# A change to a kernel

A Trainium2 kernel in raw Bass. Each change is traced through the code before it is run; then its result is given, and at the end why.

## The inputs

From the reference program:

~~~python
D_MODEL = 1024
BATCH = 1
SEQ = 256
DEPTH = 1
N_META = 16
GDN_HEADS = 8
GDN_DK = 128
GDN_DV = 128
CONV_WIDTH = 4
CHUNK = 64
ATT_HEADS = 8
ATT_KV_HEADS = 2
ATT_HD = 128
ATT_GROUP = ATT_HEADS // ATT_KV_HEADS
IDX_HEADS = 8
IDX_HD = 64
TOPK_MAX = 256
Q_BLOCK = 128
ROPE_THETA = 10000.0
D_FF = 4 * D_MODEL
EPS = 1e-6
GDN_QK_W = GDN_HEADS * GDN_DK
GDN_V_W = GDN_HEADS * GDN_DV
ATT_Q_W = ATT_HEADS * ATT_HD
ATT_KV_W = ATT_KV_HEADS * ATT_HD
SPLITS = (GDN_QK_W, GDN_QK_W, GDN_V_W, GDN_V_W, GDN_HEADS, GDN_HEADS,
          ATT_Q_W, ATT_KV_W, ATT_KV_W, IDX_HEADS * IDX_HD, IDX_HD, IDX_HEADS,
          D_MODEL, D_MODEL)
N_IN = sum(SPLITS)
GRID_W = 64
CTX_LEN = 256
N_HEADS = 8
HEAD_DIM = D_MODEL // 16
QK_W = N_HEADS * 2 * HEAD_DIM
V_W = N_HEADS * 2 * HEAD_DIM
ATTN_SCALE = HEAD_DIM ** -0.5
ROT_FREQS = HEAD_DIM // 4
ROPE_BASE = 10000.0
LAMBDA_STD = 0.1
F_GROUPS = 4
F_GROUP_DIM = D_MODEL // 8
F_W = F_GROUPS * F_GROUP_DIM
Q_OFF = 0
K_OFF = Q_OFF + QK_W
def setup_inputs(seed=0):
    out = dict(first_inputs(seed))
    for name, value in second_inputs(seed + 1).items():
        if name != "x":
            out[name + "_2"] = value
    return out
def setup_inputs(seed=0):
    import zlib
    import numpy as np
    out = dict(_drawn_inputs(seed))
    spreads = {}
    factors = {'gdn_norm': 3.819,
     'post_mix_norm': 3.606,
     'pre_mlp_norm': 4.044,
     'post_mlp_norm': 4.626,
     'ctx_2': 3.254,
     'b_mod_2': 4.923,
     'norm1_g_2': 8.0,
     'norm2_g_2': 8.0,
     'lam_q1_2': 64.0,
     'lam_k1_2': 8.0,
     'lam_q2_2': 8.0,
     'lam_k2_2': 7.838,
     'subln_g_2': 44.262,
     'b_router_group_2': 8.0,
     'b_router_expert_2': 25.706,
     'final_g_2': 23.389}
    for name, (base, spread) in spreads.items():
        noise = np.random.default_rng([zlib.crc32(name.encode()), seed]).standard_normal(out[name].shape)
        drawn = base * np.exp(spread * noise) if base else spread * noise
        out[name] = __import__('jax').numpy.asarray(drawn.astype(out[name].dtype))
    for name, factor in factors.items():
        out[name] = (out[name] * factor).astype(out[name].dtype)
    return out
~~~

## The kernel

This version passes the check below. Parts that the changes do not touch are left out, as marked.

~~~python
import math
from contextlib import ExitStack
import concourse.bass as bass
import numpy as np
from concourse import mybir
D = 1024
KT = D // 128
META = 16
SEQ = 256
T = META + SEQ
H = 8
CH = 128
NCH = SEQ // CH
NSYS = H * NCH
LEVELS = 7
META_LEVELS = 4
# ... lines 17 to 27 left out
CAP = 64
# ... lines 29 to 32 left out
MOD_TILES = 6 * D // 128
MOD_UNITS = MOD_TILES // 2
# ... lines 35 to 40 left out
C1, C1_W = _layout([("ident", 128), ("ones", 128), ("eps", 1), ("upper", 128), ("rot_att", 128), ("rot_idx", 128),
# ... lines 42 to 46 left out
SM, SM_W = _layout([("g_pre_mix", KT), ("g_post_mix", KT), ("g_pre_mlp", KT), ("g_post_mlp", KT),
                    ("g_n1", KT), ("g_n2", KT), ("g_final", KT), ("conv", 24 * 4), ("gdn_norm", 1),
                    ("subln", 1), ("b_mod", MOD_TILES), ("c", KT * 2), ("dt_bias", H), ("a_log", H),
                    ("b_router", 20)])
# ... lines 51 to 59 stand in the diff
        order += [("gate_a", u), ("bg", u)]
# ... lines 61 to 75 stand in the diff
ORDER = weight_order()
FIRST_EXPERT = ORDER.index(("e_up", 0))
BASE = FIRST_EXPERT // SLOTS
assert len(ORDER) % SLOTS == 0 and FIRST_EXPERT % SLOTS == 0
class Steps:
# ... lines 81 to 85 left out
    def settle(self):
        self.eng.wait_ge(self.sem, self.n)
# ... lines 88 to 91 left out
        self.at, self.full_when, self.free_when = {}, {}, {}
# ... lines 93 to 96 left out
        before = self.freed[bank]
# ... lines 98 to 104 left out
        self.full_when[name] = (self.full[bank], self.filled[bank])
        return self.full[bank]
def build(nc, stream, h_in, ctx_in, c1_in, c2_in, sm_in, ws_in, wr_in, lam_in, out):
    f32 = mybir.dt.float32
    ALU, ACT, AX = mybir.AluOpType, mybir.ActivationFunctionType, mybir.AxisListType.X
    mul, add, sub = ALU.mult, ALU.add, ALU.subtract
    top = ExitStack()
    with top:
        def sb(stack, name, *shape):
            return stack.enter_context(nc.sbuf_tensor(name, list(shape), f32))
        def sem(name):
            return top.enter_context(nc.semaphore(name))
        ring = sb(top, "ring", 128, SLOTS, KT * UNIT_COLS)
        c1 = sb(top, "c1", 128, C1_W)
        sm = sb(top, "sm", 128, SM_W)
        hT = sb(top, "hT", 128, KT, SEQ)
        modT = sb(top, "modT", 128, MOD_TILES, 2)
        silu_c = sb(top, "silu_c", 128, KT, 2)
        a1 = sb(top, "a1", 128, KT, 2)
        a2 = sb(top, "a2", 128, KT)
        rB = sb(top, "rB", 128, T)
        root = sb(top, "root", 128, T)
# ... lines 127 to 131 left out
        def small(name):
            a, w = SM[name]
            return sm[:, a:a + w]
        ident, ones, upper, eps = cst("ident"), cst("ones"), cst("upper"), cst("eps")
        with ExitStack() as mixer:
# ... lines 137 to 139 left out
            with ExitStack() as m:
# ... lines 141 to 148 left out
                low = sb(m, "low", 128, NSYS, 128)
                masked = sb(m, "masked", 128, 2, 512)
                prod = sb(m, "prod", 128, 2, 512)
                state = sb(m, "state", 128, 2, H * 128)
                scr = sb(m, "scr", 128, 2, 1024)
                metas = sb(m, "metas", 128, 10, 128)
# ... lines 155 to 157 left out
            with ExitStack() as m:
# ... lines 159 to 177 left out
                y_dsa = sb(m, "y_dsa", 128, H, SEQ)
        with ExitStack() as rest:
# ... lines 180 to 187 left out
            with ExitStack() as m:
# ... lines 189 to 196 left out
                heads = sb(m, "heads", 128, H, SEQ)
# ... lines 198 to 203 left out
            with ExitStack() as m:
# ... lines 205 to 207 left out
                h2tok = sb(m, "h2tok", 128, 2, D)
                rt = sb(m, "rt", 128, 24, 32)
                slot_of = sb(m, "slot_of", 128, 2, 2)
                gate_of = sb(m, "gate_of", 128, 2, 2)
# ... lines 212 to 218 stand in the diff
                ysT = sb(m, "ysT", 128, KT * 128)
# ... lines 220 to 225 left out
        psum = [top.enter_context(nc.psum_tensor(f"bank{b}", [128, 512], f32)) for b in range(8)]
        banks = Banks([sem(f"bank_full{b}") for b in range(8)], [sem(f"bank_free{b}") for b in range(8)])
# ... lines 228 to 234 left out
        act_step, dve_step, out_stored = sem("act_step"), sem("dve_step"), sem("out_stored")
        block = top.enter_context(nc.Block())
        def full(eng, name):
            eng.wait_ge(*banks.full_when[name])
# ... lines 239 to 241 left out
        def emptied(eng, name, but=0):
            eng.wait_ge(banks.free[banks.at[name]], banks.free_when[name] - but)
        sq_ready = sem("sq_ready")
        silu_ready = sem("silu_ready")
# ... lines 246 to 256 left out
        masked_ready = sem("masked_ready")
# ... lines 258 to 283 left out
        xg_full = [sem(f"xg_full{j}") for j in range(2)]
        xg_ready = [sem(f"xg_ready{j}") for j in range(2)]
# ... lines 286 to 293 left out
        LEVEL_ITEMS = [(l, g) for l in range(LEVELS) for g in (4, 0, 1, 2, 3) if g < 4 or l < META_LEVELS]
# ... lines 295 to 318 left out
        ATT = [(qt, h) for qt in range(2) for h in range(H)]
# ... lines 320 to 332 left out
        def _(pe):
# ... lines 334 to 342 left out
            def take(name, drains=1, bank=None):
                b, before = banks.take(name, drains, bank)
                if before:
                    pe.wait_ge(banks.free[b], before)
                return psum[b]
            def done(name, ins):
                ins.then_inc(banks.fill(name), 1)
            def group(dst, pairs):
                for i, (lhs, rhs) in enumerate(pairs):
                    last = nc.tensor.matmul(dst, lhs, rhs, start=(i == 0), stop=(i == len(pairs) - 1))
                return last
# ... lines 354 to 368 left out
            def mod_unit(u):
                tiles_of_unit("mod", u, silu_c, 2, [("mod", u)])
            def feature_sum(name, src, n, drains=1):
                dst = take(name, drains)
                done(name, group(dst[:, 0:n], [(ones, src[:, k, :]) for k in range(KT)]))
# ... lines 374 to 382 stand in the diff
            dst = take("gba", 2)
            for g, a in enumerate((0, META, META + CH)):
                last = group(dst[:, g * 16:(g + 1) * 16], [(nT[:, k, a:a + 128], gba[:, k, :]) for k in range(KT)])
# ... lines 386 to 389 left out
            for i in range(12):
                n = T if i < 8 else 512
# ... lines 392 to 399 stand in the diff
                last = nc.tensor.matmul(dst[:, ci * 8:(ci + 1) * 8], upper, tok[:, 3, (1 + ci) * 8:(2 + ci) * 8], start=True, stop=True)
# ... lines 401 to 426 left out
            def level_p(n):
                l, g = LEVEL_ITEMS[n]
                pe.wait_ge(masked_ready, n + 1)
# ... lines 430 to 436 left out
            def level_q(n):
# ... lines 438 to 449 left out
                done(("QT", n), last)
            for n in range(len(LEVEL_ITEMS)):
# ... lines 452 to 461 stand in the diff
            emptied(pe, ("QT", LEVEL_ITEMS.index((META_LEVELS - 1, 4))))
            done("meta_v", nc.tensor.matmul(dst[:, 0:128], metas[:, 9, :], metas[:, 7, :], start=True, stop=True))
# ... lines 464 to 555 left out
            def att_logits(n):
                qt, h = ATT[n]
                dst = take(("lg", n))
                done(("lg", n), nc.tensor.matmul(dst[:, 0:nkeys(qt)], aq[:, h, qt * 128:(qt + 1) * 128],
                                                 ak[:, h // 4, 0:nkeys(qt)], start=True, stop=True))
# ... lines 561 to 567 left out
            def att_values(n):
                qt, h = ATT[n]
                emptied(pe, ("pt", n))
                dst = take(("ao", n), 1)
# ... lines 572 to 584 stand in the diff
                    emptied(pe, ("ao", len(ATT) - 1))
                tiles_of_unit("bd", u, y_dsa, SEQ, [("bd", u)])
# ... lines 587 to 598 stand in the diff
            pe.wait_ge(sq_ready, 17)
            feature_sum("ss_ctx", sq, CTX)
            pe.wait_ge(up_ready, 16)
            for cp in range(4):
                dst = take(("down", cp))
                for kg in range(4):
                    s, cnt = unit("down", cp * 4 + kg)
                    for j in range(2):
                        for k in range(KT):
                            last = nc.tensor.matmul(dst[:, j * SEQ:(j + 1) * SEQ], by_k(s)[:, k, j * 128:(j + 1) * 128],
                                                    up[:, kg * KT + k, :], start=(kg == 0 and j == 0 and k == 0),
# ... lines 610 to 624 stand in the diff
                tiles_of_unit("q2", u, lat, SEQ, [("q2", u)])
# ... lines 626 to 648 left out
            def scores2(n):
                qt, h = ATT[n]
                for i in range(2):
                    dst = take(("s2", n, i), 2)
                    done(("s2", n, i), nc.tensor.matmul(dst[:, :], q2[64 * i:64 * i + 64, h, qt * 128:(qt + 1) * 128],
                                                        k2[64 * i:64 * i + 64, h, :], start=True, stop=True))
            def transpose2(n):
                pe.wait_ge(prob_ready, len(ATT) + n + 1)
# ... lines 657 to 660 left out
            def values2(n):
                qt, h = ATT[n]
                emptied(pe, ("at2", n))
                dst = take(("o2", n))
                done(("o2", n), group(dst[:, 0:128], [(v2[:, i, h * 128:(h + 1) * 128], aT[:, n % 2, i * 128:(i + 1) * 128]) for i in range(4)]))
# ... lines 666 to 672 left out
            def dft_tokens(g):
                emptied(pe, ("z", g))
                dst = take(("four", g))
# ... lines 676 to 692 stand in the diff
                done(("hss", j), nc.tensor.matmul(dst[:, :], ones, sq1[:, 2 * j:2 * j + 2, :], start=True, stop=True))
            def four_out(u):
# ... lines 695 to 703 left out
                else:
                    done(("fo", u), last)
            four_slot = [None]
# ... lines 707 to 712 stand in the diff
                tiles_of_unit("gate2f", u, lat, SEQ, [("gate2f", u)])
                if u % 2 == 0:
                    four_slot[0] = unit("fo", u // 2)
                four_out(u)
            pe.wait_ge(merged2_ready, 4)
            for u in range(4):
# ... lines 719 to 724 stand in the diff
            for qt in range(2):
                last = group(dst[:, qt * 20:(qt + 1) * 20], [(h2[:, k, qt * 128:(qt + 1) * 128], wr[:, k, :]) for k in range(KT)])
# ... lines 727 to 738 left out
            done("rank", group(dst[:, 32:48], [(ones, m0), (ones, m1)]))
            for b in range(8):
                pe.wait_ge(banks.free[b], banks.freed[b])
# ... lines 742 to 763 stand in the diff
                        for t in range(2):
                            a = (2 * q + t) * CAP
                            last = group(psum[2 + j][:, a:a + CAP], [(w[:, k, t * 128:(t + 1) * 128], x[:, k, :]) for k in range(KT)])
# ... lines 767 to 781 left out
                for ft in range(KT):
                    if ft % 4 == 0:
                        pe.wait_ge(ysT_ready, 2 * n + (1 + ft // 4))
# ... lines 785 to 793 left out
        def _(sp):
            sp.dma_start(qc[:, :, :], h_in).then_inc(h_loaded, 16)
            sp.dma_start(sm[:, :], sm_in).then_inc(sm_loaded, 16)
            sp.dma_start(c1[:, :], c1_in).then_inc(c1_loaded, 16)
# ... lines 798 to 823 left out
        def _(pool):
            pool.dma_start(ws[:, :], ws_in).then_inc(ws_loaded, 16)
# ... lines 826 to 831 stand in the diff
        @block.scalar
        def _(act):
            step = Steps(act, act_step)
            A = nc.scalar.activation
            def evac(name, dst, width, scale=1.0):
                src = full(act, name)[0:dst.shape[0], 0:width]
                if len(dst.shape) == 3:
                    src = src.rearrange("p (a b) -> p a b", b=dst.shape[2])
                A(dst, src, ACT.Copy, scale=scale).then_inc(free(name), 1)
            def evac_mod(u):
                evac(("mod", u), modT[:, 2 * u:2 * u + 2, :], 4)
            def rms_root(name, n, dst, width=D):
                A(dst, full(act, name)[:, 0:n], ACT.Sqrt, bias=eps, scale=1.0 / width).then_inc(free(name), 1)
            act.wait_ge(sm_loaded, 16)
            A(a1[:, :, :], small("c").rearrange("p (k n) -> p k n", n=2), ACT.Sigmoid).then_inc(sig_ready, 1)
            act.wait_ge(h_loaded, 16)
# ... lines 848 to 855 stand in the diff
            for t in range(24):
                kind, j = CONV_TILES[t]
                emptied(act, (kind, j))
                if t >= 2:
                    act.wait_ge(silu_ready, t)
                A(scr[:, t % 2, 0:T], conv_dst(t), ACT.Sigmoid).then_inc(sig_ready, 1)
            act.wait_ge(silu_ready, 25)
            for i in range(13):
                if i < 12:
# ... lines 865 to 867 left out
                    if i >= 2:
                        act.wait_ge(*banks.full_when[("l2", i - 2)])
                    A(dst if i < 8 else dst.rearrange("p (a b) -> p a b", b=SEQ), src, ACT.Square).then_inc(sq_ready, 1)
                if i >= 1:
                    j = i - 1
                    n = T if j < 8 else 512
# ... lines 874 to 881 stand in the diff
            step.settle()
# ... lines 883 to 885 left out
            A(metas[:, 4, :], metas[:, 4, :], ACT.Exp).then_inc(meta_exp_ready, 1)
            for h in range(H + 1):
                if h < H:
                    act.wait_ge(decay_arg_ready, h + 1)
                    A(scr[:, h % 2, 256:512], full(act, ("GB", h))[:, 0:256], ACT.Exp).then_inc(free(("GB", h)), 1)
# ... lines 891 to 901 left out
            for n, (l, g) in enumerate(LEVEL_ITEMS):
                w = 512 if g < 4 else 128
# ... lines 904 to 912 stand in the diff
            for ci in range(NCH):
                for hg in range(2):
                    evac(("vn", ci, hg), scr[:, hg, 512:1024], 512)
                for hg in range(2):
                    evac(("o", ci, hg), y_gdn[:, hg * 4:hg * 4 + 4, ci * 128:(ci + 1) * 128], 512)
            for u in range(4):
                A(inv[:, 4 * u:4 * u + 4, :], full(act, ("gz", u))[:, :].rearrange("p (a b) -> p a b", b=128), ACT.Sigmoid).then_inc(sig_ready, 1)
                act.wait_ge(sig_ready, 26 + u)
                A(k_tail[:, 4 * u:4 * u + 4, :], full(act, ("gz", u))[:, :].rearrange("p (a b) -> p a b", b=128), ACT.Copy).then_inc(free(("gz", u)), 1)
            emptied(act, ("o", NCH - 1, 1))
            A(low[:, :, :], y_gdn[:, :, :].rearrange("p h (c s) -> p (h c) s", s=128), ACT.Square).then_inc(sq_ready, 1)
# ... lines 924 to 940 left out
            for u in range(4):
# ... lines 942 to 948 stand in the diff
                    if n >= 2:
# ... lines 950 to 957 stand in the diff
                        act.wait_ge(*banks.full_when[("ao", k - 2)])
# ... lines 959 to 967 stand in the diff
                A(gate[:, u % 2, :], full(act, ("gate_b", u))[:, :], ACT.Sigmoid).then_inc(free(("gate_b", u)), 1)
            for u in range(4):
                bank = full(act, ("wo", u))[:, :].rearrange("p (a b) -> p a b", b=SEQ)
                ins = A(sq[:, 2 * u:2 * u + 2, :], bank, ACT.Square)
# ... lines 972 to 983 stand in the diff
            act.wait_ge(nM_ready, 1)
            A(sq[:, :, :], ctxT[:, :, :], ACT.Square).then_inc(sq_ready, 1)
            rms_root("ss_ctx", CTX, root[:, 0:CTX])
            for cp in range(4):
                bank = full(act, ("down", cp))[:, :].rearrange("p (a b) -> p a b", b=SEQ)
                ins = A(sq[:, 2 * cp:2 * cp + 2, :], bank, ACT.Square)
# ... lines 990 to 1003 stand in the diff
                evac(("k2", 2 * u), k2[:, 2 * u, :], 512)
                evac(("k2", 2 * u + 1), k2[:, 2 * u + 1, :], 512)
            for u in range(4):
                for tp in range(2):
# ... lines 1008 to 1014 stand in the diff
                        act.wait_ge(*banks.full_when[("at2", n - 2)])
# ... lines 1016 to 1033 stand in the diff
                rms_root(("hss", j), 512, q2[:, 2 * j:2 * j + 2, :].rearrange("p a b -> p (a b)"), 128)
            for u in range(4):
# ... lines 1036 to 1045 stand in the diff
            A(rflat(180, 2), rflat(180, 2), ACT.Exp).then_inc(rexp_ready, 1)
            for qt in range(2):
                for i in range(2):
                    evac(("ht", qt, i), h2tok[:, qt, i * 512:(i + 1) * 512], 512)
            def expert_pass(pair, n):
                act.wait_ge(spread_full, n + 1)
# ... lines 1052 to 1058 stand in the diff
                for j in range(2):
                    act.wait_ge((unit_used, unit_used2)[j][5], n + ((BASE + 1) if j == 0 else 1))
                    A(ys[:, :, j * CAP:(j + 1) * CAP], psum[j][:, :].rearrange("p (a b) -> p a b", b=CAP), ACT.Copy).then_inc(ys_ready, 1)
                for i in range(2):
                    act.wait_ge(ysT_full, 2 * n + (1 + i))
                    A(ysT[:, i * 512:(i + 1) * 512], psum[2 + i][:, :], ACT.Copy).then_inc(ysT_ready, 1)
# ... lines 1065 to 1069 left out
        def _(dve):
            step = Steps(dve, dve_step)
            TT, TS, STT, CP = nc.vector.tensor_tensor, nc.vector.tensor_scalar, nc.vector.scalar_tensor_tensor, nc.vector.tensor_copy
            def split(ap, b):
                return ap.rearrange("p (a b) -> p a b", b=b)
            def over(ap, n):
                return ap.unsqueeze(1).to_broadcast([ap.shape[0], n, ap.shape[1]])
            def each(ap, n):
                return ap.unsqueeze(2).to_broadcast([ap.shape[0], ap.shape[1], n])
# ... lines 1079 to 1091 left out
            TT(silu_c[:, :, :], small("c").rearrange("p (k n) -> p k n", n=2), a1[:, :, :], mul).then_inc(silu_ready, 1)
# ... lines 1093 to 1096 left out
            TT(tok[:, 1, :].rearrange("p (g n) -> p g n", n=8), bank[:, 0:48].rearrange("p (g n) -> p g n", n=16)[:, :, 8:16],
               over(small("dt_bias"), 3), add).then_inc(free("gba"), 1)
# ... lines 1099 to 1102 left out
            def silu(t):
                dve.wait_ge(sig_ready, t + 2)
                TT(conv_dst(t), conv_dst(t), scr[:, t % 2, 0:T], mul).then_inc(silu_ready, 1)
# ... lines 1106 to 1121 left out
            for i in range(12):
# ... lines 1123 to 1129 left out
                else:
                    q = qc[:, 2 * (i - 8):2 * (i - 8) + 2, META:T]
                    STT(q, q, 128.0 ** -0.5, split(r, SEQ), mul, mul).then_inc(normed_ready, 1)
# ... lines 1133 to 1145 left out
            CP(split(metas[:, 3, :], META), vc[:, :, 0:META]).then_inc(tri_ready, 1)
            emptied(dve, "gct", 1)
            TS(tok[:, 6, 0:16], psum[banks.at["gct"]][:, 0:16], -1.0, None, mul).then_inc(free("gct"), 1)
# ... lines 1149 to 1154 left out
            TS(metas[:, 4, :], bank[:, 0:128], mcol[:, 0:1], 0.0, sub, ALU.min).then_inc(meta_arg_ready, 1)
# ... lines 1156 to 1162 left out
            TT(metas[:, 5, :], metas[:, 5, :], bank[:, 128:256], mul).then_inc(free("metaGB"), 1)
            step(TS(metas[:, 6, :], kbank[:, 128:256], mcol[:, 2:3], None, mul))
            TS(metas[:, 7, :], kbank[:, 256:384], mcol[:, 1:2], None, mul).then_inc(free("metaK"), 1)
# ... lines 1166 to 1176 left out
            def decay_use(h):
# ... lines 1178 to 1184 left out
                TT(low[:, 2 * h:2 * h + 2, :], split(bank[:, 0:256], 128), split(dt, 128), mul).then_inc(free(("KQ", h)), 1)
                step(TT(qc[:, h, META:T], qc[:, h, META:T], scr[:, h % 2, 256:512], mul))
                emptied(dve, ("KQ", h))
                TT(low[:, 2 * h:2 * h + 2, :], low[:, 2 * h:2 * h + 2, :], split(full(dve, ("GB", h))[:, 256:512], 128), mul).then_inc(free(("GB", h)), 1)
            for h in range(H + 1):
                if h < H:
                    decay_args(h)
                if h >= 1:
# ... lines 1193 to 1208 stand in the diff
                xt = metas[:, 9:10, :] if g == 4 else invT[:, 4 * g:4 * g + 4, :]
                w = 1 if g == 4 else 4
                if l == 0:
                    emptied(dve, ("P", n))
                    step(TT(x, over(ident, w), split(prod[:, n % 2, 0:w * 128], 128), sub))
                    TT(xt, over(ident, w), split(full(dve, ("QT", n))[:, 0:w * 128], 128), sub).then_inc(free(("QT", n)), 1)
                    return
# ... lines 1216 to 1226 stand in the diff
                    bank = full(dve, ("kS", ci, hg))
# ... lines 1228 to 1259 left out
            for i, (kind, j) in enumerate(ROPES):
# ... lines 1261 to 1267 left out
                TT(split(rot1[:, 0:w * n], n), split(bank[:, 0:w * n], n), over(sin, w), mul).then_inc(free(("rot", i)), 1)
# ... lines 1269 to 1271 left out
                TT(raw, split(rot1[:, 0:w * n], n), split(rot2[:, 0:w * n], n), add).then_inc(roped_ready, 1)
            emptied(dve, "iw")
            for n, (qt, h) in enumerate(ATT):
# ... lines 1275 to 1278 left out
                else:
                    dve.wait_ge(score_ready, n)
                    STT(sc, relu[:, n % 2, 0:nkeys(qt)], iw[:, qt, h:h + 1], sc, mul, add).then_inc(score_ready, 1)
            dve.wait_ge(score_ready, len(ATT))
# ... lines 1283 to 1296 left out
            def merge_a(u):
                emptied(dve, ("gate_a", u))
                TT(merged[:, 2 * u:2 * u + 2, :], split(gate[:, u % 2, :], SEQ), split(full(dve, ("bg", u))[:, :], SEQ), mul).then_inc(free(("bg", u)), 1)
# ... lines 1300 to 1306 left out
            for n in range(len(ATT) + 1):
                if n < len(ATT):
# ... lines 1309 to 1312 left out
                    STT(lmask[:, n % 2, 0:w], full(dve, ("lg", n))[:, 0:w], 128.0 ** -0.5, bias[:, qt, 0:w], mul, add).then_inc(free(("lg", n)), 1)
# ... lines 1314 to 1322 left out
            for u in range(4):
# ... lines 1324 to 1327 left out
                TT(merged[:, 2 * u:2 * u + 2, :], merged[:, 2 * u:2 * u + 2, :], split(gated[:, :], SEQ), add).then_inc(merged_ready, 1)
# ... lines 1329 to 1332 left out
            TT(hT[:, :, :], hT[:, :, :], mix[:, :, :], add).then_inc(h1_ready, 1)
# ... lines 1334 to 1345 left out
            TT(ctxT[:, :, :], ctxT[:, :, :], over(rB[:, 0:CTX], KT), mul).then_inc(h1_ready, 1)
            inv_rms("ss_mlp", SEQ)
            emptied(dve, ("down", 3))
# ... lines 1349 to 1363 stand in the diff
            inv_rms("ss_x", SEQ)
# ... lines 1365 to 1374 left out
            for i in range(8):
# ... lines 1376 to 1379 left out
                TT(split(rot3[:, 0, :], SEQ), split(bank[:, :], SEQ), over(cst2("sin_ax"), 2), mul).then_inc(free(("rot2", i)), 1)
# ... lines 1381 to 1383 left out
                TT(raw, split(rot3[:, 0, :], SEQ), split(rot3[:, 1, :], SEQ), add).then_inc(roped2_ready, 1)
            for n in range(len(ATT) + 1):
                if n < len(ATT):
# ... lines 1387 to 1389 left out
                    dve.wait_ge(banks.free[banks.at[("s2", n, 1)]], banks.free_when[("s2", n, 1)] - 1)
                    TS(st[:, 2:4], st[:, 0:2], 0.125, None, mul).then_inc(nmax_ready, 1)
                if n >= 1:
# ... lines 1393 to 1401 left out
                    STT(esc[:, k % 2, 0, :], esc[:, k % 2, 1, :], st[:, 7:8], esc[:, k % 2, 0, :], mul, add).then_inc(prob_ready, 1)
# ... lines 1403 to 1413 left out
            for u in range(4):
# ... lines 1415 to 1417 left out
                emptied(dve, ("gate2f", u))
                TT(rot3[:, u % 2, :], gate2[:, 1, :], full(dve, ("fo", u))[:, :], mul).then_inc(free(("fo", u)), 1)
# ... lines 1420 to 1425 stand in the diff
                    k = 2 * u + j
                    ins = STT(hT[:, k, :], bank[:, j * SEQ:(j + 1) * SEQ], modT[:, 16 + k, 0:1], hT[:, k, :], mul, add)
# ... lines 1428 to 1433 left out
            for k in range(KT):
                ins = TS(h2[:, k, :], h2[:, k, :], modT[:, 24 + k, 0:1], None, add)
                if k == KT - 1:
# ... lines 1437 to 1442 stand in the diff
            rank = over(rflat(300, 4), 2)
# ... lines 1444 to 1458 left out
            TT(logits, bank[:, 0:40].rearrange("p (q n) -> p q n", n=20), over(small("b_router"), 2), add).then_inc(free("router"), 1)
# ... lines 1460 to 1516 left out
            def expert_pass(pair, n):
# ... lines 1518 to 1533 left out
                for j in range(2):
                    dve.wait_ge(sig_w1_ready[j], n + 1)
                    stp(TT(sg[:, j, :], sg[:, j, :], psum[2 + j][:, 0:4 * CAP], mul))
                    TT(hid[:, j, :, :], split(sg[:, j, :], CAP), split(psum[2 + j][:, 4 * CAP:8 * CAP], CAP), mul).then_inc(hid_ready[j], 1)
# ... lines 1538 to 1682 left out
~~~

## The check

Each version is built for the chip and then run in the instruction-level simulator with its race detector on. The run must end, and the outputs must be finite and agree with the reference within bounds. A version can fail by a data race, a semaphore race, a deadlock, NaN or inf, wrong values, a read of memory that it has not written, or a refusal by the build. The simulator fills memory that was never written with NaN and refuses most reads of bytes that still belong to an earlier tile. The race detector takes semaphore waits and drains, with what follows from them, as order. Queue order serves between TensorE's matmuls and transposes, except in the row-tile case below; on another engine it does not order a compute instruction's write after an earlier compute instruction's read, whatever the distance. It also counts as data races, when nothing orders them, two engines on one PSUM bank and 32-partition quadrant, reads included; two matmuls from different row tiles of one tiling mode into one bank and quadrant; and two Pool instructions in which different Q7 cores both read or both write the same 16 partitions, the cores being counted from each operand's start partition. A wait on an engine's compute instruction covers its earlier compute instructions. Most reads of SBUF or PSUM bytes last written under another tensor's name are refused, padding included.

## Change 1, to the kernel above

~~~diff
--- before.py
+++ after.py
@@ -51,9 +51,8 @@
 C2_AT = C1["upper"][0]
 WS, WS_W = _layout([("gba", KT * 16), ("ik", KT * 128), ("iw", KT * 8)])
 def weight_order():
-    order = [("mod", u) for u in range(4)]
-    order += [("gk", u) for u in range(4)] + [("gv", u) for u in range(4)] + [("gq", u) for u in range(4)]
-    order += [("mod", u) for u in range(4, 16)]
+    order = [("gk", u) for u in range(4)] + [("gv", u) for u in range(4)] + [("gq", u) for u in range(4)]
+    order += [("mod", u) for u in range(6)]
     order += [("gz", u) for u in range(4)] + [("aq", u) for u in range(4)] + [("ak", 0), ("av", 0)]
     order += [("iq", u) for u in range(2)]
     for u in range(4):
@@ -61,15 +60,17 @@
     for u in range(4):
         order += [("gate_b", u), ("bd", u)]
     order += [("wo", u) for u in range(4)]
-    order += [("mod", u) for u in range(16, 20)]
+    order += [("mod", u) for u in range(6, 11)]
     order += [("up", u) for u in range(16)]
     order += [("down", u) for u in range(16)]
-    order += [("mod", u) for u in range(20, 24)]
+    order += [("mod", u) for u in range(11, 16)]
     order += [("q2", u) for u in range(4)] + [("k2", u) for u in range(4)] + [("v2", u) for u in range(4)]
     order += [("f2", u) for u in range(2)]
+    order += [("mod", 16), ("mod", 17)]
     for u in range(4):
-        order += [("gate2a", u), ("ao", u), ("gate2f", u)] + ([("fo", u // 2)] if u % 2 == 0 else [])
+        order += [("gate2a", u)] + ([("mod", 18), ("mod", 19)] if u == 0 else []) + [("ao", u), ("gate2f", u)] + ([("fo", u // 2)] if u % 2 == 0 else [])
     order += [("wo2", u) for u in range(4)]
+    order += [("mod", u) for u in range(20, 24)]
     for e in range(N_EXP):
         order += [("e_up", 4 * e + u) for u in range(4)] + [("e_down", 2 * e + u) for u in range(2)]
     return order
@@ -212,7 +213,7 @@
                 pick = sb(m, "pick", 128, 2, 2 * CAP)
                 pick_gated = sb(m, "pick_gated", 128, 2, 2 * CAP)
                 spread = sb(m, "spread", 128, SEQ)
-                xg = sb(m, "xg", 128, 2, KT * CAP)
+                xg = sb(m, "xg", 128, KT, 2 * CAP)
                 sg = sb(m, "sg", 128, 2, 4 * CAP)
                 hid = sb(m, "hid", 128, 2, 4, CAP)
                 ys = sb(m, "ys", 128, KT, 2 * CAP)
@@ -374,9 +375,6 @@
             pe.wait_ge(c1_loaded, 16)
             pe.wait_ge(sq_ready, 1)
             feature_sum("ss_in", vc[:, :, :], T)
-            pe.wait_ge(silu_ready, 1)
-            for u in range(4):
-                mod_unit(u)
             pe.wait_ge(nT_ready, 1)
             pe.wait_ge(ws_loaded, 16)
             gba = ws[:, 0:KT * 16].rearrange("p (k n) -> p k n", n=16)
@@ -392,8 +390,9 @@
                 pe.wait_ge(sq_ready, 2 + i)
                 dst = take(("l2", i), 1)
                 done(("l2", i), nc.tensor.matmul(dst[:, 0:n], ones, scr[:, i % 2, 0:n], start=True, stop=True))
-                if i % 4 == 3:
-                    mod_unit(4 + i // 4)
+            pe.wait_ge(silu_ready, 1)
+            for u in range(4):
+                mod_unit(u)
             pe.wait_ge(tri_ready, 1)
             dst = take("gct", 2)
             for ci in range(NCH):
@@ -452,10 +451,9 @@
                 level_p(n)
                 if n >= 1:
                     level_q(n - 1)
-                if n % 4 == 3 and 7 + n // 4 < 16:
-                    mod_unit(7 + n // 4)
+            mod_unit(4)
             level_q(len(LEVEL_ITEMS) - 1)
-            mod_unit(15)
+            mod_unit(5)
             assert ORDER[at[0]] == ("gz", 0), ORDER[at[0]]
             pe.wait_ge(scan_ready, 1)
             dst = take("meta_v", 1)
@@ -572,13 +570,14 @@
                 g = h // 4
                 done(("ao", n), group(dst[:, 0:128], [(av[0:m, i, g * 128:(g + 1) * 128], probT[0:m, n % 2, i * 128:(i + 1) * 128])
                                                       for i, (a, m) in enumerate(key_tiles(qt))]))
-            for n in range(len(ATT) + 2):
-                if n < len(ATT):
-                    att_logits(n)
+            att_logits(0)
+            for n in range(len(ATT) + 3):
+                if n + 1 < len(ATT):
+                    att_logits(n + 1)
                 if 1 <= n <= len(ATT):
                     att_transpose(n - 1)
-                if n >= 2:
-                    att_values(n - 2)
+                if n >= 3:
+                    att_values(n - 3)
             for u in range(4):
                 tiles_of_unit("gate_b", u, real, SEQ, [("gate_b", u)])
                 if u == 0:
@@ -587,12 +586,14 @@
             pe.wait_ge(merged_ready, 4)
             for u in range(4):
                 tiles_of_unit("wo", u, merged, SEQ, [("wo", u)])
-            for u in range(16, 20):
-                mod_unit(u)
             pe.wait_ge(sq_ready, 15)
             feature_sum("ss_mix", sq, SEQ)
+            for u in range(6, 9):
+                mod_unit(u)
             pe.wait_ge(sq_ready, 16)
             feature_sum("ss_h1", sq, SEQ)
+            for u in range(9, 11):
+                mod_unit(u)
             pe.wait_ge(nM_ready, 1)
             for u in range(16):
                 tiles_of_unit("up", u, nM, SEQ, [("up", u)])
@@ -610,15 +611,17 @@
                                                     stop=(kg == 3 and k == KT - 1), skip_group_check=True)
                     last.then_inc(unit_used[s], 1)
                 banks.full_when[("down", cp)] = (unit_used[s], cnt)
-            for u in range(20, 24):
-                mod_unit(u)
             pe.wait_ge(lamp_ready, 1)
             dst = take("lam")
             done("lam", nc.tensor.matmul(dst[:, 0:2], ones[0:64, :], lam[0:64, 4:6], start=True, stop=True))
             pe.wait_ge(sq_ready, 18)
             feature_sum("ss_mlp", sq, SEQ)
+            for u in range(11, 14):
+                mod_unit(u)
             pe.wait_ge(sq_ready, 19)
             feature_sum("ss_x", sq1, SEQ)
+            for u in range(14, 16):
+                mod_unit(u)
             pe.wait_ge(hcl_ready, 1)
             lat = hcl[:, :, CTX:CTX + SEQ]
             for u in range(4):
@@ -676,17 +679,20 @@
                 done(("four", g), group(dst[:, 0:SEQ], [(zdft[:, g, nt, p * 128:(p + 1) * 128], dft_n[:, (2 * nt + p) * SEQ:(2 * nt + p + 1) * SEQ])
                                                         for nt in range(2) for p in range(2)]))
             pe.wait_ge(roped2_ready, 8)
-            for n in range(len(ATT) + 2):
-                if n < len(ATT):
-                    scores2(n)
+            scores2(0)
+            for n in range(len(ATT) + 3):
+                if n + 1 < len(ATT):
+                    scores2(n + 1)
+                if n < 2:
+                    mod_unit(16 + n)
                 if 2 <= n < 6:
                     dft_features(n - 2)
                 if 4 <= n < 8:
                     dft_tokens(n - 4)
                 if 1 <= n <= len(ATT):
                     transpose2(n - 1)
-                if n >= 2:
-                    values2(n - 2)
+                if n >= 3:
+                    values2(n - 3)
             pe.wait_ge(sq_ready, 20)
             for j in range(4):
                 dst = take(("hss", j))
@@ -707,6 +713,8 @@
             for u in range(4):
                 tiles_of_unit("gate2a", u, lat, SEQ, [("gate2a", u)])
                 if u == 0:
+                    mod_unit(18)
+                    mod_unit(19)
                     pe.wait_ge(heads_ready, 1)
                     emptied(pe, ("four", 3))
                 tiles_of_unit("ao", u, heads, SEQ, [("ao2", u)])
@@ -719,6 +727,8 @@
                 tiles_of_unit("wo2", u, merged2, SEQ, [("wo2", u)])
             pe.wait_ge(sq_ready, 21)
             feature_sum("ss_x1", sq2, SEQ)
+            for u in range(20, 24):
+                mod_unit(u)
             pe.wait_ge(h2_ready, 1)
             pe.wait_ge(wr_loaded, 16)
             dst = take("router")
@@ -742,22 +752,22 @@
             pe.wait_ge(zeros_ready, 1)
             acc = psum[4:8]
             for b in range(4):
-                nc.tensor.matmul(acc[b][:, :], xg[:, 0, 0:128], xg[:, 1, :], start=True, stop=False, skip_group_check=True)
+                nc.tensor.matmul(acc[b][:, :], xg[:, 0, :], xg[:, 4:8, :], start=True, stop=False, skip_group_check=True)
             def expert_pass(pair, n):
                 loaded = [16 * (pair + (BASE + 1)), 16 * (pair + 1)]
                 pe.wait_ge(pick_ready, n + 1)
                 for qt in range(2):
                     last = nc.tensor.transpose(psum[2][:, qt * 128:(qt + 1) * 128], pick_gated[:, qt, :], ident)
                 last.then_inc(spread_full, 1)
-                for j in range(2):
-                    for ft in range(KT):
-                        last = group(psum[j][:, ft * CAP:(ft + 1) * CAP],
-                                     [(h2tok[:, qt, ft * 128:(ft + 1) * 128], pick[:, qt, j * CAP:(j + 1) * CAP]) for qt in range(2)])
-                    last.then_inc(xg_full[j], 1)
+                for ft in range(KT):
+                    last = group(psum[ft // 4][:, (ft % 4) * 2 * CAP:(ft % 4 + 1) * 2 * CAP],
+                                 [(h2tok[:, qt, ft * 128:(ft + 1) * 128], pick[:, qt, :]) for qt in range(2)])
+                    if ft % 4 == 3:
+                        last.then_inc(xg_full[ft // 4], 1)
                 pe.wait_ge(spread_ready, n + 1)
                 for j in range(2):
-                    pe.wait_ge(xg_ready[j], n + 1)
-                    x = xg[:, j, :].rearrange("p (k c) -> p k c", c=CAP)
+                    pe.wait_ge(xg_ready[1 - j], n + 1)
+                    x = xg[:, :, j * CAP:(j + 1) * CAP]
                     for q in range(4):
                         pe.wait_ge((unit_loaded, unit_loaded2)[j][q], loaded[j])
                         w = (ring, ring2)[j][:, q, :].rearrange("p (k n) -> p k n", n=UNIT_COLS)
@@ -826,6 +836,17 @@
             pool.dma_start(hT[:, :, :], h_in[:, :, META:T]).then_inc(res_loaded, 16)
             pool.dma_start(wr[:, :, :], wr_in).then_inc(wr_loaded, 16)
             pool.dma_start(lam[0:64, 0:4], lam_in).then_inc(lam_loaded, 16)
+            emptied(pool, ("GB", H - 1))
+            for n, (l, g) in enumerate(LEVEL_ITEMS):
+                if n >= 2:
+                    pool.wait_ge(*banks.full_when[("P", n - 2)])
+                a, _w = C1["levels"]
+                m = c1[:, a + 128 * l:a + 128 * (l + 1)]
+                if g == 4:
+                    nc.gpsimd.tensor_tensor(masked[:, n % 2, 0:128], metas[:, 5, :], m, mul).then_inc(masked_ready, 1)
+                else:
+                    nc.gpsimd.tensor_tensor(masked[:, n % 2, :].rearrange("p (a b) -> p a b", b=128), low[:, 4 * g:4 * g + 4, :],
+                                            m.unsqueeze(1).to_broadcast([128, 4, 128]), mul).then_inc(masked_ready, 1)
             pool.wait_ge(merged_ready, 4)
             pool.dma_start(ctxT[:, :, :], ctx_in).then_inc(ctx_loaded, 16)
             pool.dma_start(c2[:, :], c2_in).then_inc(c2_loaded, 16)
@@ -848,8 +869,6 @@
             A(vc[:, :, :], qc[:, :, :], ACT.Square).then_inc(sq_ready, 1)
             act.wait_ge(c1_loaded, 16)
             rms_root("ss_in", T, root[:, :])
-            for u in range(4):
-                evac_mod(u)
             bank = full(act, "gba")
             A(tok[:, 0, :].rearrange("p (g n) -> p g n", n=8), bank[:, 0:48].rearrange("p (g n) -> p g n", n=16)[:, :, 0:8],
               ACT.Sigmoid).then_inc(free("gba"), 1)
@@ -874,8 +893,8 @@
                     if j >= 2:
                         act.wait_ge(normed_ready, j - 1)
                     A(scr[:, j % 2, 512:512 + n], full(act, ("l2", j))[:, 0:n], ACT.Sqrt, bias=eps).then_inc(free(("l2", j)), 1)
-                    if j % 4 == 3:
-                        evac_mod(4 + j // 4)
+            for u in range(4):
+                evac_mod(u)
             act.wait_ge(absx_ready, 1)
             step(A(tok[:, 2, :], tok[:, 2, :], ACT.Exp, scale=-1.0))
             step(A(tok[:, 7, 0:8], small("a_log"), ACT.Exp))
@@ -904,9 +923,9 @@
                 if n >= 2:
                     act.wait_ge(*banks.full_when[("QT", n - 2)])
                 evac(("P", n), prod[:, n % 2, 0:w], w)
-                if n % 4 == 3:
-                    evac_mod(7 + n // 4)
-            evac_mod(15)
+                if n == len(LEVEL_ITEMS) - 1:
+                    evac_mod(4)
+            evac_mod(5)
             evac("meta_v", metas[:, 3, :], 128)
             for hg in range(2):
                 evac(("S0", hg), state[:, 0, hg * 512:(hg + 1) * 512], 512)
@@ -942,7 +961,7 @@
                 if u >= 2:
                     emptied(act, ("bg", u - 2))
                 A(gate[:, u % 2, :], full(act, ("gate_a", u))[:, :], ACT.Sigmoid).then_inc(free(("gate_a", u)), 1)
-            for n in range(len(ATT) + 2):
+            for n in range(len(ATT) + 4):
                 if n < len(ATT):
                     qt, h = ATT[n]
                     act.wait_ge(nmax_ready, n + 1)
@@ -950,8 +969,8 @@
                         act.wait_ge(*banks.full_when[("pt", n - 2)])
                     A(prob[:, n % 2, 0:nkeys(qt)], lmask[:, n % 2, 0:nkeys(qt)], ACT.Exp, bias=stat[:, n % 2, 0:1],
                       accum_out=stat[:, n % 2, 1:2]).then_inc(pexp_ready, 1)
-                if 1 <= n <= len(ATT):
-                    k = n - 1
+                if 2 <= n < len(ATT) + 2:
+                    k = n - 2
                     qt, h = ATT[k]
                     bank = full(act, ("pt", k))
                     if k >= 2:
@@ -959,9 +978,9 @@
                     nt = len(key_tiles(qt)) - 1
                     step(A(probT[:, k % 2, 0:nt * 128], bank[:, 0:nt * 128], ACT.Copy))
                     A(probT[0:META, k % 2, nt * 128:(nt + 1) * 128], bank[0:META, nt * 128:(nt + 1) * 128], ACT.Copy).then_inc(free(("pt", k)), 1)
-                if n >= 2:
-                    qt, h = ATT[n - 2]
-                    evac(("ao", n - 2), y_dsa[:, h, qt * 128:(qt + 1) * 128], 128)
+                if n >= 4:
+                    qt, h = ATT[n - 4]
+                    evac(("ao", n - 4), y_dsa[:, h, qt * 128:(qt + 1) * 128], 128)
             for u in range(4):
                 if u >= 2:
                     emptied(act, ("bd", u - 2))
@@ -972,12 +991,14 @@
                 if u == 3:
                     ins.then_inc(sq_ready, 1)
                 evac(("wo", u), mix[:, 2 * u:2 * u + 2, :], 512)
-            for u in range(16, 20):
+            rms_root("ss_mix", SEQ, root[:, 0:SEQ])
+            for u in range(6, 9):
                 evac_mod(u)
-            rms_root("ss_mix", SEQ, root[:, 0:SEQ])
             act.wait_ge(h1_ready, 1)
             A(sq[:, :, :], hT[:, :, :], ACT.Square).then_inc(sq_ready, 1)
             rms_root("ss_h1", SEQ, root[:, 0:SEQ])
+            for u in range(9, 11):
+                evac_mod(u)
             for u in range(16):
                 A(up[:, 2 * u:2 * u + 2, :], full(act, ("up", u))[:, :].rearrange("p (a b) -> p a b", b=SEQ), ACT.Relu).then_inc(free(("up", u)), 1)
             act.wait_ge(ctx_loaded, 16)
@@ -990,14 +1011,16 @@
                 if cp == 3:
                     ins.then_inc(sq_ready, 1)
                 evac(("down", cp), mix[:, 2 * cp:2 * cp + 2, :], 512)
-            for u in range(20, 24):
-                evac_mod(u)
             A(lam[:, 6:8], full(act, "lam")[:, 0:2], ACT.Exp).then_inc(free("lam"), 1)
             act.wait_ge(h1_ready, 2)
             rms_root("ss_mlp", SEQ, root[:, 0:SEQ])
+            for u in range(11, 14):
+                evac_mod(u)
             act.wait_ge(h1_ready, 3)
             A(sq1[:, :, :], hT[:, :, :], ACT.Square).then_inc(sq_ready, 1)
             rms_root("ss_x", SEQ, root[:, 0:SEQ])
+            for u in range(14, 16):
+                evac_mod(u)
             for u in range(4):
                 evac(("q2", u), q2[:, 2 * u:2 * u + 2, :], 512)
             for u in range(4):
@@ -1008,7 +1031,7 @@
                     evac(("v2", u, tp), v2[:, 2 * tp:2 * tp + 2, u * 256:(u + 1) * 256], 512)
             for u in range(2):
                 evac(("f2", u), f2[:, 2 * u:2 * u + 2, :], 512)
-            for n in range(len(ATT) + 2):
+            for n in range(len(ATT) + 4):
                 if n < len(ATT):
                     act.wait_ge(nmax_ready, len(ATT) + n + 1)
                     if n >= 2:
@@ -1016,18 +1039,20 @@
                     for i in range(2):
                         A(esc[:, n % 2, i, :], full(act, ("s2", n, i))[:, :], ACT.Exp, bias=stat2[:, n % 2, 2 + i:3 + i], scale=0.125,
                           accum_out=stat2[:, n % 2, 4 + i:5 + i]).then_inc(free(("s2", n, i)), 1)
+                if n < 2:
+                    evac_mod(16 + n)
                 if 2 <= n < 6:
                     evac(("z", n - 2), zdft[:, n - 2, :, :], 512)
                 if 4 <= n < 8:
                     evac(("four", n - 4), four[:, n - 4, :], SEQ)
-                if 1 <= n <= len(ATT):
-                    k = n - 1
+                if 2 <= n < len(ATT) + 2:
+                    k = n - 2
                     if k >= 2:
                         act.wait_ge(*banks.full_when[("o2", k - 2)])
                     evac(("at2", k), aT[:, k % 2, :], 512)
-                if n >= 2:
-                    qt, h = ATT[n - 2]
-                    evac(("o2", n - 2), heads[:, h, qt * 128:(qt + 1) * 128], 128)
+                if n >= 4:
+                    qt, h = ATT[n - 4]
+                    evac(("o2", n - 4), heads[:, h, qt * 128:(qt + 1) * 128], 128)
             emptied(act, ("o2", len(ATT) - 1))
             A(sq1[:, :, :], heads[:, :, :], ACT.Square).then_inc(sq_ready, 1)
             for j in range(4):
@@ -1036,10 +1061,15 @@
                 if u >= 1:
                     act.wait_ge(merged2_ready, u)
                 A(gate2[:, 0, :], full(act, ("gate2a", u))[:, :], ACT.Sigmoid).then_inc(free(("gate2a", u)), 1)
+                if u == 0:
+                    evac_mod(18)
+                    evac_mod(19)
                 A(gate2[:, 1, :], full(act, ("gate2f", u))[:, :], ACT.Sigmoid).then_inc(free(("gate2f", u)), 1)
             emptied(act, ("wo2", 3))
             A(sq2[:, :, :], hT[:, :, :], ACT.Square).then_inc(sq_ready, 1)
             rms_root("ss_x1", SEQ, root[:, 0:SEQ])
+            for u in range(20, 24):
+                evac_mod(u)
             act.wait_ge(rexp_arg_ready, 1)
             A(rflat(80, 8), rflat(80, 8), ACT.Exp).then_inc(rexp_ready, 1)
             act.wait_ge(rexp_arg_ready, 2)
@@ -1052,7 +1082,7 @@
                 A(spread[:, :], psum[2][:, 0:SEQ], ACT.Copy).then_inc(spread_ready, 1)
                 for j in range(2):
                     act.wait_ge(xg_full[j], n + 1)
-                    A(xg[:, j, :], psum[j][:, :], ACT.Copy).then_inc(xg_ready[j], 1)
+                    A(xg[:, 4 * j:4 * j + 4, :], psum[j][:, :].rearrange("p (a b) -> p a b", b=2 * CAP), ACT.Copy).then_inc(xg_ready[j], 1)
                 for j in range(2):
                     act.wait_ge((unit_used, unit_used2)[j][3], n + ((BASE + 1) if j == 0 else 1))
                     A(sg[:, j, :], psum[2 + j][:, 0:4 * CAP], ACT.Sigmoid).then_inc(sig_w1_ready[j], 1)
@@ -1193,16 +1223,6 @@
                     decay_use(h - 1)
             emptied(dve, ("TR", H - 1))
             TT(split(scr[:, 0, :], 128), over(metas[:, 6, :], H), each(cst("head_rows"), 128), mul).then_inc(scan_ready, 1)
-            def mask_level(n):
-                l, g = LEVEL_ITEMS[n]
-                if n >= 2:
-                    dve.wait_ge(*banks.full_when[("P", n - 2)])
-                a, _w = C1["levels"]
-                m = c1[:, a + 128 * l:a + 128 * (l + 1)]
-                if g == 4:
-                    TT(masked[:, n % 2, 0:128], metas[:, 5, :], m, mul).then_inc(masked_ready, 1)
-                else:
-                    TT(split(masked[:, n % 2, :], 128), low[:, 4 * g:4 * g + 4, :], over(m, 4), mul).then_inc(masked_ready, 1)
             def update_inverse(n):
                 l, g = LEVEL_ITEMS[n]
                 x = metas[:, 8:9, :] if g == 4 else inv[:, 4 * g:4 * g + 4, :]
@@ -1216,11 +1236,7 @@
                 if ("Q", n) in banks.at:
                     TT(x, x, split(full(dve, ("Q", n))[:, 0:w * 128], 128), sub).then_inc(free(("Q", n)), 1)
                 TT(xt, xt, split(full(dve, ("QT", n))[:, 0:w * 128], 128), sub).then_inc(free(("QT", n)), 1)
-            emptied(dve, ("GB", H - 1))
-            mask_level(0)
             for n in range(len(LEVEL_ITEMS)):
-                if n + 1 < len(LEVEL_ITEMS):
-                    mask_level(n + 1)
                 update_inverse(n)
             for ci in range(NCH):
                 for hg in range(2):
@@ -1349,15 +1365,16 @@
             scaled(mix, mix, small("g_post_mlp"), SEQ)
             step.settle()
             TT(hT[:, :, :], hT[:, :, :], mix[:, :, :], add).then_inc(h1_ready, 1)
-            emptied(dve, ("mod", MOD_UNITS - 1))
-            step(TT(modT[:, :, :], modT[:, :, :], each(small("b_mod"), 2), add))
+            def mod_bias(a, b):
+                emptied(dve, ("mod", b // 2 - 1))
+                step(TT(modT[:, a:b, :], modT[:, a:b, :], each(small("b_mod")[:, a:b], 2), add))
+            mod_bias(0, 16)
             emptied(dve, "lam")
             step(TT(lam[:, 4:5], lam[:, 7:8], lam[:, 6:7], sub))
             step(TS(small("subln"), small("subln"), 1.0 - LAM_INIT, None, mul))
             step.settle()
             step(TS(lam[:, 5:6], lam[:, 4:5], -LAM_INIT, None, add))
             step(STT(a1[:, :, :], modT[:, 8:16, :], 1.0, each(small("g_n1"), 2), add, mul))
-            step(STT(a2[:, :], modT[:, 32:40, 0], 1.0, small("g_n2"), add, mul))
             step.settle()
             for k in range(KT):
                 step(TS(hcl[:, k, 0:CTX], ctxT[:, k, :], a1[:, k, 1:2], modT[:, k, 1:2], mul, add))
@@ -1420,6 +1437,9 @@
                 emptied(dve, ("ao2", u))
                 emptied(dve, ("fo", u))
                 TT(m, m, rot3[:, u % 2, :], add).then_inc(merged2_ready, 1)
+            mod_bias(16, 40)
+            step.settle()
+            step(STT(a2[:, :], modT[:, 32:40, 0], 1.0, small("g_n2"), add, mul))
             for u in range(4):
                 bank = full(dve, ("wo2", u))
                 for j in range(2):
@@ -1437,6 +1457,7 @@
                     ins.then_inc(h2_ready, 1)
                 else:
                     step(ins)
+            mod_bias(40, 48)
             nc.vector.memset(xg[:, :, :], 0.0).then_inc(zeros_ready, 1)
             for j in range(4):
                 step(nc.vector.memset(rflat(300 + j, 1), float(4 - j)))
~~~

### Trace

1. Inventory of the diff, in order.
- `weight_order`: mod units become 0-5 after `gq`, 6-10 after `wo`, 11-15 after `down`, 16-17 after `f2`, 18-19 after `gate2a` 0, and 20-23 after `wo2`.
- `xg` becomes `[128, KT, 2*CAP]`.
- PE: mods 0-3 move after the l2 loop, mods 4 and 5 to the end of the levels, the others to match the order. Both attention loops gain one score of lookahead, and values lag by 3.
- PE experts: gathers write 128 columns per `ft`, four per bank 0/1. The `xg_ready` waits are swapped and the zero matmuls resliced.
- Pool: takes over the `masked` writes and `masked_ready`.
- ACT: mod evacuations move, `pt`/`at2` lag by 2, `ao`/`o2` lag by 4, and the `xg` copies are reshaped.
- DVE: `mask_level` is removed with its `emptied(dve, ("GB", H - 1))` and `P(n-2)` waits. The bias is split into `mod_bias(0,16)`, `(16,40)` and `(40,48)`, and `a2` moves.

2. Weight stream. The counts are 6+5+5+2+2+4 = 24, as before, so `FIRST_EXPERT` and `BASE` do not move. PE consumption: 12 conv units, then mods 0-3, 4, 5, then `gz`, which the assert confirms. After `wo` come 6-8 and 9-10, then `up`. After `down` come 11-13 and 14-15, then `q2`. After `f2`, mods 16 and 17 at loop n=0,1. `gate2a` 0, 18, 19, `ao` 0, `gate2f` 0, `fo` 0 also agrees. The orders match.

3. Early mods. Does `silu_c` still precede them? `pe.wait_ge(silu_ready, 1)` moved with them, and DVE's first increment is the `silu_c` write. ACT evacuates mods 0-3 after its last `l2` root, before `absx_ready`; PE issues them before `gct`. No cycle.

4. Bias ranges. Unit u fills `modT[2u:2u+2]`. `mod_bias(0,16)` waits for mod 7, giving tiles 0-15, which is what `a1` (8:16) and `hcl` (0:8) read after `step.settle()`. `mod_bias(16,40)` waits for mod 19, then settles, then `a2` reads 32:40 and the `wo2` updates read 16+k. ACT writes later tiles on disjoint bytes. Tiles 40:48 wait for mod 23, and PE issues 20-23 before waiting on `h2_ready`, so DVE is not blocked.

5. Is `a2` visible when h2 is formed, now that no settle follows it directly? ACT's square waits `emptied(act, ("wo2", 3))`, whose increment comes from DVE instructions after `a2`. PE's `ss_x1` waits on that square, and DVE's root for h2 comes from it. That chain covers `a2`.

6. First attention loop. PE: lg0; n=0 lg1; n=1 lg2, pt0; n=2 lg3, pt1; n=3 lg4, pt2, ao0; the last trip n=18 gives ao15. ACT: trip n does exp n, pt(n-2), ao(n-4); the last trip n=19 gives ao15. Every index is covered once.
`prob[n%2]` is guarded by pt(n-2) full, and `probT[k%2]` by ao(k-2) full, issued before it is needed.
Banks, taken as a rotation of eight (the selecting lines are left out): at steady trip m, lg(m+1) follows pt(m-4), pt(m-1) follows ao(m-6), and ao(m-3) follows lg(m-1). ACT drains the first two by its trip m-2, which needs only ao(m-6), pt(m-4) and lg(m-2), all issued. No cycle.

7. Second loop. Takes: s0 0-1, s1 2-3, mod16 4, s2 5-6, mod17 7, at0 8, s3 9-10, z0 11, at1 12, s4 13-14, z1 15, at2 16, o0 17, s5 18-19, z2 20, four0 21, at3 22, o1 23. Take 12 needs mod16, drained in ACT trip 0. Take 15 needs mod17, trip 1. Take 20 needs at1, ACT trip 3 behind z1, issued. Take 24 needs at2, ACT trip 4 behind z2, four0 and o0, all issued. From trip 8 to trip 14 there are four takes per trip, and at(m-1) reuses at(m-3) or an older output, drained one ACT trip earlier. Trip 18 issues o15 and ACT trip 19 evacuates it. `aT` is guarded by o2(k-2). The loop drains without a wait cycle.

8. Gate phase: PE issues gate2a 0, mod18, mod19, ao2, gate2f; ACT drains gate2a, 18, 19, gate2f. Same order. The `ss_mix`, `ss_h1`, `ss_mlp` and `ss_x` groups also pair in order.

9. Experts. `psum[ft // 4]` receives 4 x 128 = 512 columns, one bank. ACT copies bank j to `xg[:, 4j:4j+4, :]`, and expert j reads columns `j*CAP`, the columns of its pick. Can expert 0 read `xg` before both halves land? It waits `xg_ready[1]`, incremented after half 0's copy on ACT, and a wait covers earlier ACT work. Expert 1 then waits the other. Overwriting in pass n+1 waits `xg_full`, after all PE reads of pass n. Each `start` clears flags, not data, as the Trainium skill's PSUM page says, and each prior group in the bank is complete. The zero matmul has rhs `[128,4,128]` and a 512-column dst, the same form as `hss`; `memset` writes all of `xg`.

10. Pool masks. Operands are fp32 in SBUF from partition 0, with no PSUM, legal for GpSimd. `emptied(pool, ("GB", H - 1))` waits DVE's last `low` write, so `low` and the earlier `metas[:, 5]` are complete. Reuse of `masked[n%2]` waits P(n-2) full. Pool DMAs behind this wait only for `merged_ready`, later anyway. On one Pool queue each core keeps its own partitions.

11. What did the removed DVE placement order? Before, `masked_ready >= n+1` also covered `update_inverse` up to n-2, hence the `inv` that `level_p(n)` reads at level 1 and above. Now it no longer does. Item 5 (l=1, g=4) reads `metas` 8/9 written by update 0. Its bank wait, with two takes per level-0 item, would fall on P1, drained by ACT, so it does not order DVE. A separate wait on QT of (l-1, g) is needed; the lines after `pe.wait_ge(masked_ready, n + 1)` in `level_p` are left out. The printed `emptied(pe, ("QT", LEVEL_ITEMS.index((META_LEVELS - 1, 4))))` shows the kernel waiting for updates by that explicit idiom. Likewise, whether `level_q` reads `masked` is unseen; the kept P(n-2) guard treats P as its only reader. Neither point is a shown fault.

12. DVE itself: update n waits QT(n) full. `x` at level 0 waits for P evacuation by ACT, after ACT's whole GB loop, so the removed GB wait loses nothing there.

13. Weighing. No printed line gives a deadlock, stale read or bad value. The riskiest new access is Pool's `masked` production, freed from DVE's update order. Its own accesses are closed by `emptied(pool, ("GB", H - 1))` and the P(n-2) wait. The remaining doubt is a data race on `inv` if the unseen lines leaned on the old queue order. The forecast is a pass.

Verdict before the run: it passes the check (chance of passing: 75 in 100).

### Result

The version failed with a data race.

~~~text
RaceCondition: Single-core race (core 0)
WRITE(prod) without proper synchronization with prior op READ(prod) which is DVE instruction #244, but this WRITE is only synchronized with DVE instructions through #242.
Prior Instruction I-6179 : DVE TensorTensor wait:S[bank_free5]>=10 out=[dt.float32@metas_set+1024:[[1280, 128], [1, 128]]] in=[dt.float32@c1_set:[[3433, 128], [1, 128]], dt.float32@prod_set:[[1024, 128], [1, 128]]] op=AluOpType.subtract  update:S[dve_step]++1
Current Instruction I-4874 : ACT Activation wait:S[bank_full0]>=9 out=[dt.float32@prod_set:[[1024, 128], [1, 512]]] in=[dt.float32@bank0_set:[[512, 128], [1, 512]], 0, 1, 0] func=ActivationFunctionType.Copy  update:S[bank_free0]++1
~~~

## Trying a fix

The prior line is DVE's level-0 read of `prod`: width 128 and output `metas_set+1024`, which is `metas[:, 8, :]`, make it `update_inverse(0)`, waiting on `bank_free5>=10`. The current line, with `bank_full0>=9`, is ACT's 512-wide `evac(("P", n), ...)` into slot 0, so n=2. ACT waits only for QT(0) full, which covers PE's reads. Formerly P(2) also followed `mask_level(2)`, queued on DVE after `update_inverse(0)`. Moving `masked_ready` to Pool removed that order. ACT must wait for DVE's release of QT(n-2), which follows the `prod` read. Placed there, the wait likely also restores order for `inv` and `invT`: if `level_q(n-2)` waits for P(n-2) emptied, `level_p(n)` follows update n-4, and a group's items are four or five apart.

~~~diff
--- before.py
+++ after.py
@@ -922,5 +922,5 @@
                 w = 512 if g < 4 else 128
                 if n >= 2:
-                    act.wait_ge(*banks.full_when[("QT", n - 2)])
+                    emptied(act, ("QT", n - 2))
                 evac(("P", n), prod[:, n % 2, 0:w], w)
                 if n == len(LEVEL_ITEMS) - 1:
~~~

QT(n-2) is released by the last instruction of update n-2, so ACT's overwrite follows both PE's and DVE's reads of the slot. PE issues `level_q(n - 2)` before P(n), and update n-2 needs nothing from ACT beyond P(n-2), so no wait cycle arises. The remaining risk is an unseen line: `level_p` reading an inverse not covered by the new chain, or `level_q` reading `masked`. A pass is more likely. Chance of passing: 82 in 100.

The patched version passed the check.

The run confirms that waiting for DVE's release of `("QT", n - 2)` closes the race; the patched version was not run on a chip. It cures the fault and adds more order than the reported race needs: the printed `update_inverse` reads `prod` at level 0 alone, so a wait that follows a later level's update guards no DVE read of `prod`. Whether `inv` and `invT` rely on the wait there depends on left-out lines. "ACT waits only for QT(0) full" is false, since `evac` also waits for P(2). What it says of `inv` guesses at left-out lines and stays unproven.

## Why change 1 failed

The rule is the check's: semaphore waits give order, and one engine's finished read says nothing of another's unless it has waited for that one. Before the change, mask n stood behind update n-2 on DVE, and ACT inherited that order through `masked_ready` and P(n) full. A chip could be harmed: the Trainium skill's architecture overview calls unsynchronised access by independent engines a real hazard.

The trace in hindsight. Step 11 asked the right question and counted correctly that `masked_ready >= n+1` used to cover updates through n-2. It followed that lost order only to PE's reads of `inv` and of `metas` 8/9, and never asked which buffers DVE reads in those updates and who rewrites them.

Step 12 looked at the level 0 update but checked only that the data had arrived, by the wait for P's evacuation. Pairing item 0's read with item 2's write would have shown the gap. Step 13's "No printed line gives a deadlock, stale read or bad value" missed this overwrite, though both sides of it are printed. It named Pool's production of `masked` as the riskiest access and `inv` as the remaining doubt, while the access that failed was ACT's write of `prod`.

The passing run does not settle whether `inv` was exposed in the failing version, because the patched version waits for update n-2 at every level and may order those reads too.

To carry over. When work that raises a semaphore moves from one engine to another, list every read and write the old engine made before each increment. For each buffer so read, check that its next overwrite still waits on that reader; for each buffer so written, check that the next read or write, the old engine's own included, still waits on that writer.
